# Hybrid attention and convolution layer with product-key experts and gated embedding

A Trainium2 kernel in Tile, and a series of changes to it. Each change is traced through the code, then its result is given.

The first scope projects x into latents (lath, latl) and convolution channels (yT). It then runs 32 attention items in a software pipeline: scores at step s, transposes at s - 2 and values at s - 3, while the generator `fill` feeds latent up-projections, convolution taps and the embedding product into the gaps. Most fp32 products are split into high and low float32r parts and formed with three matmuls by `mm3`, with ScalarE and VectorE making the split. mixh and mixl take the slots of lath and latl and collect the attention half (k 0 to 3) and the convolution half (k 4 to 7) for the output projection, after which product-key routing, dense and gathered experts and a gated head follow. Dependencies between emitted instructions are tracked automatically, so correctness rests on the order of emission, on slot reuse by tag, and on generators having been advanced far enough before their data is read.

## The inputs

The reference program's inputs, by name, type and shape:

~~~text
x: float32 [1, 512, 1024]
p: float32 [1, 1, 512, 256]
positions: int32 [1, 512]
attn_norm: float32 [1, 1024]
w_in: float32 [1, 1024, 1824]
q_norm: float32 [1, 512]
w_uq: float32 [1, 512, 768]
kv_norm: float32 [1, 256]
w_ukv: float32 [1, 256, 1024]
conv_w: float32 [1, 31, 512]
conv_b: float32 [1, 512]
conv_ln_g: float32 [1, 512]
conv_ln_b: float32 [1, 512]
attn_out_norm: float32 [1, 512]
conv_out_norm: float32 [1, 512]
w_out: float32 [1, 1024, 1024]
ffn_norm: float32 [1, 1024]
peer_wq: float32 [1, 1024, 1024]
peer_keys: float32 [1, 8, 2, 128, 64]
peer_u: float32 [1, 16384, 1024]
peer_v: float32 [1, 16384, 1024]
pl_norm: float32 [1, 1024]
pl_gate_w: float32 [1, 1024, 1024]
pl_gate_b: float32 [1, 1024]
pl_proj: float32 [1, 256, 1024]
final_norm: float32 [1024]
~~~

## The kernel

This version passes the check below. Parts that the changes do not touch are left out, as marked.

~~~python
import math
from contextlib import ExitStack
import concourse.bass as bass
import concourse.tile as tile
from concourse import mybir
from concourse.masks import make_identity
from concourse._compat import with_exitstack
F32 = mybir.dt.float32
F32R = mybir.dt.float32r
BF16 = mybir.dt.bfloat16
F16 = mybir.dt.float16
I32 = mybir.dt.int32
U32 = mybir.dt.uint32
AF = mybir.ActivationFunctionType
ALU = mybir.AluOpType
AX = mybir.AxisListType
PSUM = bass.MemoryType.PSUM
DRAM = bass.MemoryType.DRAM
P = 128
T = 512
NT = T // P
D = 1024
KD = D // P
QR = 512
KVR = 256
RP = 32
CC = 512
INW = QR + KVR + RP + 2 * CC
NH = 8
DN = 64
DV = 64
DQ = DN + RP
CK = 31
NK = 128
TOPK = 16
NSL = NH * TOPK
PLE = 256
EPS = 1e-6
NCAND = 80
TD = 3 * P
TCH = 16
NTC = TD // TCH
GCH = 8
RING = 17
AHEAD = 2
RBUF = 3
WBUF = 4
EARLY = 66
SPILL = EARLY - 15
GSC = 32768.0
OCH = 8
OG_ACT = 2
GBUF = 4
G_EARLY = 40
G_FROM = 20
N_ROUTE = 231
CONV_PE = (1,)
TAPS = (9, 7, 7, 0)
FILL = (2.5, 2.0, 1.5, 1.0)
LAG_T = 2
LAG_V = 3
LN_AT = 20
W_PAIR = 4.3
W_SOLO = 1.9
FREQS = [1.0, 0.5623413324356079, 0.3162277638912201, 0.17782793939113617,
# ... lines 66 to 69 left out
TWO_PI = [6.28125, 0.00193023681640625, 5.066394805908203e-06, 3.968374517882012e-09]
INV_2PI = 0.15915493667125702
HALF_PI = 1.5707963705062866
MAGIC = 12582912.0
PI_LIM = 3.1415925
PV = {"attn_norm": (0, 8), "q_norm": (8, 4), "kv_norm": (12, 2), "conv_w": (14, 124),
      "conv_b": (138, 4), "mix_norm": (142, 8), "ffn_norm": (150, 8), "pl_norm": (158, 8)}
NPV = 166
@with_exitstack
def hymba_layer(ctx, tc, x, xT, p_t, pos, pvec, conv_ln_g, conv_ln_b, w_in, w_uq, w_ukv, w_out,
                ffn_norm, peer_wq, keys_t, u_tab, u_t, v_tab, gate_w, gate_b, proj_w, final_norm, out):
    nc = tc.nc
    const = ctx.enter_context(tc.tile_pool(name="const", bufs=1))
    stat = ctx.enter_context(tc.tile_pool(name="stat", bufs=4))
    identf = const.tile([P, P], F32, name="identf")
    make_identity(nc, identf)
    identb = const.tile([P, P], BF16, name="identb")
    nc.vector.tensor_copy(identb, identf)
    maskb = const.tile([P, P], BF16, name="maskb")
    nc.gpsimd.memset(maskb, 0.0)
    nc.gpsimd.affine_select(out=maskb, in_=maskb, pattern=[[-1, P]], compare_op=ALU.is_ge,
                            fill=-1e30, base=0, channel_multiplier=1)
    mhalf = const.tile([P, 1], F32, name="mhalf")
    nc.vector.memset(mhalf, -0.5)
    pv = const.tile([P, NPV], F32, name="pv")
    nc.sync.dma_start(pv, pvec)
    pos_i = const.tile([P, NT], I32, name="pos_i")
    nc.sync.dma_start(pos_i, pos)
    def gain(name, k):
        o, n = PV[name]
        return pv[:, o + k:o + k + 1]
    def rsqrt_mean(ss, n, name):
        v = stat.tile([P, 1], F32, name=name + "_v", tag="rs_v")
        nc.vector.tensor_scalar(v, ss, 1.0 / n, EPS, op0=ALU.mult, op1=ALU.add)
        r = stat.tile([P, 1], F32, name=name + "_r", tag=name)
        nc.gpsimd.tensor_tensor(r, v, mhalf, op=ALU.pow)
        return r
    def sumsq(src, width, junk_pool, name):
        ss = stat.tile([P, 1], F32, name=name, tag="ss")
        junk = junk_pool.tile([P, D], BF16, name="junk", tag="junk", bufs=1)
        nc.scalar.activation(junk[:, :width], src, AF.Square, accum_out=ss)
        return ss
    def split_hi(hi, src, g=None):
        if g is None:
            nc.scalar.activation(hi, src, AF.Copy)
        else:
            nc.scalar.activation(hi, src, AF.Copy, scale=g)
    def split_lo(lo, src, hi, g=None):
        nc.vector.scalar_tensor_tensor(lo, src, 1.0 if g is None else g, hi.bitcast(F32),
                                       op0=ALU.mult, op1=ALU.subtract)
    def split(hi, lo, src, g=None):
        split_hi(hi, src, g)
        split_lo(lo, src, hi, g)
    def mm3(ps, lh, ll, rh, rl, first, last):
        nc.tensor.matmul(ps, lh, rh, start=first, stop=False)
        nc.tensor.matmul(ps, lh, rl, start=False, stop=False)
        nc.tensor.matmul(ps, ll, rh, start=False, stop=last)
    mixp = ctx.enter_context(tc.tile_pool(name="mixp", bufs=1))
    wst = ctx.enter_context(tc.tile_pool(name="wst", bufs=RBUF))
    def rows(w, k, c0, c1):
        return w[k * P:(k + 2) * P, c0:c1].rearrange("(i p) n -> p i n", p=P)
    def wpair(srcs, n, gains):
        r = wst.tile([P, 2, 512], F32, name="wr2", tag="wr")
        hi = wst.tile([P, 2, 512], F32R, name="wh2", tag="wh", bufs=WBUF)
        lo = wst.tile([P, 2, 512], F32R, name="wl2", tag="wl", bufs=WBUF)
        o = 0
        for src in srcs:
            w = src.shape[-1]
            nc.sync.dma_start(r[:, :, o:o + w], src)
            o += w
        if gains is None:
            split(hi[:, :, :n], lo[:, :, :n], r[:, :, :n])
        else:
            for i in range(2):
                split(hi[:, i, :n], lo[:, i, :n], r[:, i, :n], gains[i])
        return hi, lo
    dram = ctx.enter_context(tc.tile_pool(name="dram", bufs=1, space=DRAM))
    ppd = dram.tile([NT, P, D], F32, name="ppd")
    with ExitStack() as fs:
        psp = fs.enter_context(tc.tile_pool(name="psp", bufs=7, space=PSUM))
        psc = fs.enter_context(tc.tile_pool(name="psc", bufs=1, space=PSUM))
        tmp = fs.enter_context(tc.tile_pool(name="tmp", bufs=2))
        mid = fs.enter_context(tc.tile_pool(name="mid", bufs=1))
        def bank():
            return psp.tile([P, 512], F32, name="bank", tag="bank")
        def bank4():
            return bank().rearrange("p (a b) -> p a b", a=4)
        xh = mid.tile([P, KD, T], F32R, name="xh", tag="xh")
        xl = mid.tile([P, KD, T], F32R, name="xl", tag="xl")
        rx = []
        def load_x(k):
            r = wst.tile([P, 2, 512], F32, name="xraw", tag="wr")
            nc.sync.dma_start(r, rows(xT, k, 0, T))
            for i in range(2):
                split(xh[:, k + i], xl[:, k + i], r[:, i])
        def x_stats(t):
            xr = wst.tile([P, D], F32, name="xr", tag="wr")
            nc.sync.dma_start(xr, x[t * P:(t + 1) * P, :])
            rx.append(rsqrt_mean(sumsq(xr, D, tmp, f"ssx{t}"), D, f"rx{t}"))
        waiting = []
        def flush():
            while waiting:
                waiting.pop(0)()
        def project(w, spans, gname, consume, before=None, after=None):
            n = sum(b - a for a, b in spans)
            ps = [bank() for _ in range(NT)]
            for k2 in range(0, KD, 2):
                if before:
                    before(k2)
# ... lines 179 to 187 left out
            for t in range(NT):
                waiting.append(consume(t, ps[t][:, :n]))
        sin_t = mid.tile([P, NT, 16], F32, name="sin_t")
        cos_t = mid.tile([P, NT, 16], F32, name="cos_t")
        def rotary_tables():
            pos_f = mid.tile([P, NT], F32, name="pos_f")
            nc.vector.tensor_copy(pos_f, pos_i)
            ang = mid.tile([P, NT, 16], F32, name="ang")
            for i in range(16):
                nc.vector.tensor_scalar(ang[:, :, i], pos_f, FREQS[i], None, op0=ALU.mult)
            for dst, shift in ((sin_t, 0.0), (cos_t, 0.25)):
                kt = mid.tile([P, NT, 16], F32, name="kt")
# ... lines 200 to 202 left out
                red = mid.tile([P, NT, 16], F32, name="red")
# ... lines 204 to 211 left out
        yT = mid.tile([P, 4, CK - 1 + T], F32, name="yT")
        nc.vector.memset(yT[:, :, :CK - 1], 0.0)
        def use_glu(half):
            def use(t, ps):
                y = tmp.tile([P, 256], F32, name="y", tag="y", bufs=4)
                nc.scalar.activation(y, ps[:, 256:], AF.Sigmoid, scale=rx[t])
                nc.vector.scalar_tensor_tensor(y, ps[:, :256], rx[t], y, op0=ALU.mult, op1=ALU.mult)
                def turn():
                    pt = bank4()
                    for c in range(2):
                        nc.tensor.transpose(pt[:, c], y[:, c * P:(c + 1) * P], identf)
                    nc.scalar.activation(yT[:, 2 * half:2 * half + 2, CK - 1 + t * P:CK - 1 + (t + 1) * P],
                                         pt[:, :2], AF.Copy)
                return turn
            return use
        cacc = mid.tile([P, 4, T], F32, name="cacc")
        def tap(c, j):
            o = PV["conv_w"][0] + c * CK + j
            return pv[:, o:o + 1]
# ... lines 231 to 243 left out
        def conv_pe():
            for c in CONV_PE:
                yh = mid.tile([P, CK - 1 + T], F32R, name="yh", tag="yh")
                yl = mid.tile([P, CK - 1 + T], F32R, name="yl", tag="yl")
                split(yh, yl, yT[:, c])
                ps = psc.tile([P, T], F32, name="cps", tag="cps")
                for j in range(CK):
                    dh = tmp.tile([P, P], F32R, name="dh", tag="dh", bufs=3)
                    dl = tmp.tile([P, P], F32R, name="dl", tag="dl", bufs=3)
                    split(dh, dl, identf, tap(c, j))
                    mm3(ps, dh, dl, yh[:, j:j + T], yl[:, j:j + T], j == 0, j == CK - 1)
                    yield 0.64
                nc.scalar.activation(cacc[:, c], ps, AF.Identity, bias=gain("conv_b", c))
        conv = conv_dve()
        def taps(n):
            for _ in range(n):
                next(conv, None)
        kpe = mid.tile([P, NT, RP], F32, name="kpe")
        rq, rkv = {}, {}
        lath = mixp.tile([P, KD, T], F32R, name="lath", tag="mixh")
        latl = mixp.tile([P, KD, T], F32R, name="latl", tag="mixl")
        def use_kv(t, ps):
            kvf = tmp.tile([P, KVR], F32, name="kvf", tag="y", bufs=4)
            nc.scalar.activation(kvf, ps[:, :KVR], AF.Copy, scale=rx[t])
            nc.vector.tensor_scalar(kpe[:, t], ps[:, KVR:], rx[t], None, op0=ALU.mult)
            def turn():
                rkv[t] = rsqrt_mean(sumsq(kvf, KVR, tmp, "sskv"), KVR, f"rkv{t}")
                pt = bank4()
                for c in range(2):
                    nc.tensor.transpose(pt[:, c], kvf[:, c * P:(c + 1) * P], identf)
                split(lath[:, 4:6, t * P:(t + 1) * P], latl[:, 4:6, t * P:(t + 1) * P], pt[:, :2])
            return turn
        def use_q(t, ps):
            qf = tmp.tile([P, QR], F32, name="qf", tag="f512", bufs=4)
            nc.scalar.activation(qf, ps, AF.Copy, scale=rx[t])
            def turn():
                rq[t] = rsqrt_mean(sumsq(qf, QR, tmp, "ssq"), QR, f"rq{t}")
                pt = bank4()
                for c in range(4):
                    nc.tensor.transpose(pt[:, c], qf[:, c * P:(c + 1) * P], identf)
                split(lath[:, 0:4, t * P:(t + 1) * P], latl[:, 0:4, t * P:(t + 1) * P], pt)
            return turn
        A0 = QR + KVR + RP
        def glu_spans(half):
            c0 = A0 + half * 256
            return [(c0, c0 + 256), (c0 + CC, c0 + CC + 256)]
# ... lines 290 to 294 left out
        def rotate(dst, src, scale, t, heads):
            if scale is None:
                s = src
            else:
                s = tmp.tile([P, NH, RP], F32, name="rsrc", tag="rsrc")
# ... lines 300 to 303 left out
            m = tmp.tile([P, NH, 16], F32, name="rm", tag="rm")
            m = m[:, :heads]
            m2 = tmp.tile([P, NH, 16], F32, name="rm2", tag="rm2")
# ... lines 307 to 314 left out
        def tr_heads(src, h0, dst, t):
            pt = bank4()
            for j in range(4):
                nc.tensor.transpose(pt[:DQ, j], src[:, j], identf)
            nc.scalar.activation(dst[:DQ, h0:h0 + 4, t * P:(t + 1) * P], pt[:DQ], AF.Copy)
        kT = mid.tile([P, NH, T], F32, name="kT", tag="xh")
        vhl = mid.tile([P, NT, NH, 2, DV], F32R, name="vhl")
        kro = mid.tile([P, NT, RP], F32, name="kro")
        for t in range(NT):
            rotate(kro[:, t:t + 1], kpe[:, t:t + 1], None, t, 1)
        qT = mid.tile([P, NH, T], F32, name="qT", tag="xl")
        def use_ukv(c, t, ps):
            kf = tmp.tile([P, 4, DQ], F32, name="kf", tag="kf")
            nc.vector.tensor_copy(kf[:, :, DN:], kro[:, t:t + 1].to_broadcast([P, 4, RP]))
            pr = ps.rearrange("p (h d) -> p h d", h=4)
            nc.scalar.activation(kf[:, :, :DN], pr[:, :, :DN], AF.Copy, scale=rkv[t])
            vh = vhl[:, t, c * 4:c * 4 + 4, 0]
            nc.scalar.activation(vh, pr[:, :, DN:], AF.Copy, scale=rkv[t])
            nc.vector.scalar_tensor_tensor(vhl[:, t, c * 4:c * 4 + 4, 1], pr[:, :, DN:], rkv[t],
                                           vh.bitcast(F32), op0=ALU.mult, op1=ALU.subtract)
            return lambda: tr_heads(kf, c * 4, kT, t)
        def use_uq(c, t, ps):
            qs = tmp.tile([P, 4, DQ], F32, name="qs", tag="kf")
            pr = ps.rearrange("p (h d) -> p h d", h=4)
            nc.scalar.activation(qs[:, :, :DN], pr[:, :, :DN], AF.Copy, scale=rq[t])
            rotate(qs[:, :, DN:], pr[:, :, DN:], rq[t], t, 4)
            return lambda: tr_heads(qs, c * 4, qT, t)
        made = set()
        def units(c):
            for kind, w, kn, n, gname, ko, use in (("kv", w_ukv, 2, 512, "kv_norm", 4, use_ukv),
                                                   ("q", w_uq, 4, 384, "q_norm", 0, use_uq)):
                ws = [wpair([rows(w, k, c * n, c * n + n)], n, [gain(gname, k), gain(gname, k + 1)])
                      for k in range(0, kn, 2)]
                for t in range(NT):
                    ps = bank()[:, :n]
                    for k in range(kn):
                        hi, lo = ws[k // 2]
                        mm3(ps, lath[:, ko + k, t * P:(t + 1) * P], latl[:, ko + k, t * P:(t + 1) * P],
                            hi[:, k % 2, :n], lo[:, k % 2, :n], k == 0, k == kn - 1)
                    turn = use(c, t, ps)
                    flush()
                    waiting.extend((turn, lambda key=(kind, c, t): made.add(key)))
                    if t == NT - 1 and kind == "q":
                        flush()
                    yield kn * n * 3 / 2400
        scale = DQ ** -0.5
        def tr_split(src, hi, lo, t):
            pt = bank4()
            for c in range(4):
                nc.tensor.transpose(pt[:, c], src[:, c * P:(c + 1) * P], identf)
            split(hi[:, :, t * P:(t + 1) * P], lo[:, :, t * P:(t + 1) * P], pt)
        lng = mid.tile([P, CC], F32, name="lng")
        lnb = mid.tile([P, CC], F32, name="lnb")
        nc.sync.dma_start(lng, conv_ln_g.partition_broadcast(P))
        nc.sync.dma_start(lnb, conv_ln_b.partition_broadcast(P))
        def conv_branch(t):
            ct = bank4()
            for c in range(4):
                nc.tensor.transpose(ct[:, c], cacc[:, c, t * P:(t + 1) * P], identf)
            cf = ct.rearrange("p a b -> p (a b)")
            bs = stat.tile([P, 6], F32, name="bs", tag="bs")
            nc.vector.bn_stats(bs, cf)
            ba = stat.tile([P, 2], F32, name="ba", tag="ba")
            nc.vector.bn_aggr(ba, bs)
            rl = rsqrt_mean(ba[:, 1:2], 1, "rl")
            yield
            cn = tmp.tile([P, CC], F32, name="cn", tag="cn", bufs=3)
            nc.vector.tensor_scalar(cn, cf, ba[:, 0:1], rl, op0=ALU.subtract, op1=ALU.mult)
            nc.vector.tensor_tensor(cn, cn, lng, op=ALU.mult)
            nc.vector.tensor_tensor(cn, cn, lnb, op=ALU.add)
            th = tmp.tile([P, CC], F32, name="th", tag="junk", bufs=1)
            nc.scalar.activation(th, cn, AF.Tanh, scale=0.5)
            yield
            nc.vector.scalar_tensor_tensor(cn, th, 1.0, cn, op0=ALU.add, op1=ALU.mult)
            rc = rsqrt_mean(sumsq(cn, CC, tmp, "ssc"), 4 * CC, "rc")
            yield
            nc.vector.tensor_scalar(cn, cn, rc, 0.5, op0=ALU.mult, op1=ALU.mult)
            yield
            yield cn
        atts = {}
        def att_scores(t, h):
            nk = (t + 1) * P
            sp = bank()
            nc.tensor.matmul(sp[:, :nk], qT[:DQ, h, t * P:(t + 1) * P], kT[:DQ, h, :nk], start=True, stop=False)
            nc.tensor.matmul(sp[:, t * P:nk], identb, maskb, start=False, stop=True)
            mx = stat.tile([P, 1], F32, name="mx", tag="mx")
            nc.vector.tensor_reduce(mx, sp[:, :nk], axis=AX.X, op=ALU.max)
            nc.vector.tensor_scalar(mx, mx, -scale, None, op0=ALU.mult)
            pr = tmp.tile([P, 512], F32, name="prob", tag="f512", bufs=4)
            sm = stat.tile([P, 1], F32, name="sm", tag="sm")
            nc.scalar.activation(pr[:, :nk], sp[:, :nk], AF.Exp, bias=mx, scale=scale, accum_out=sm)
            rs = stat.tile([P, 1], F32, name="rs", tag="rs", bufs=6)
            nc.vector.reciprocal(rs, sm)
            return pr, rs
        def att_transpose(t, h, pr):
            pt = bank4()
            for j in range(t + 1):
                nc.tensor.transpose(pt[:, j], pr[:, j * P:(j + 1) * P], identf)
            ph = tmp.tile([P, 4, P], F32R, name="ph", tag="ph", bufs=3)
            pl = tmp.tile([P, 4, P], F32R, name="pl", tag="pl", bufs=3)
            split(ph[:, :t + 1], pl[:, :t + 1], pt[:, :t + 1])
            return ph, pl
        def att_values(t, h, ph, pl, rs):
            if t not in atts:
                atts[t] = tmp.tile([P, NH, DV], F32, name="att", tag="att", bufs=4)
            att = atts[t]
            av = bank()[:, :2 * DV].rearrange("p (a d) -> p a d", a=2)
            for j in range(t + 1):
                nc.tensor.matmul(av.rearrange("p a d -> p (a d)"), ph[:, j],
                                 vhl[:, j, h].rearrange("p a d -> p (a d)"), start=j == 0, stop=False)
                nc.tensor.matmul(av[:, 0], pl[:, j], vhl[:, j, h, 0], start=False, stop=j == t)
            nc.scalar.activation(att[:, h], av[:, 0], AF.Copy, scale=rs)
            nc.vector.scalar_tensor_tensor(att[:, h], av[:, 1], rs, att[:, h], op0=ALU.mult, op1=ALU.add)
            if h == NH - 1:
                af = att.rearrange("p h d -> p (h d)")
                ra = rsqrt_mean(sumsq(af, CC, tmp, "ssa"), CC, "ra")
                nc.vector.tensor_scalar(af, af, ra, None, op0=ALU.mult)
        def embedding():
            pth, ptl = wpair([rows(p_t, 0, 0, T)], T, None)
            for n in range(2):
                hi, lo = wpair([rows(proj_w, 0, n * 512, n * 512 + 512)], 512, None)
                for t in range(NT):
                    ps = bank()
                    for k in range(2):
                        mm3(ps, pth[:, k, t * P:(t + 1) * P], ptl[:, k, t * P:(t + 1) * P], hi[:, k], lo[:, k],
                            k == 0, k == 1)
                    po = tmp.tile([P, 512], F32, name="po", tag="cn", bufs=3)
                    nc.scalar.activation(po, ps, AF.Copy)
                    nc.sync.dma_start(ppd[t, :, n * 512:n * 512 + 512], po)
                    yield 1.28
        def filler():
            yield from units(0)
            yield from units(1)
            yield from conv_pe()
            made.add("conv")
            yield from embedding()
        fill = filler()
        items = [(t, h) for c in range(2) for t in range(NT) for h in range(c * 4, c * 4 + 4)]
        n_it = len(items)
        soft, tran = {}, {}
        branch = [(t, conv_branch(t)) for t in range(NT)]
        credit = 0.0
        def norm_step():
            if not branch:
                return False
            cn = next(branch[0][1])
            if cn is not None:
                tr_split(cn, mixh[:, 4:8], mixl[:, 4:8], branch.pop(0)[0])
            return True
        for s in range(n_it + 7):
            if s < n_it:
                t, h = items[s]
                while ("q", h // 4, t) not in made:
                    next(fill)
                soft[s] = att_scores(t, h)
            if 0 <= s - LAG_T < n_it:
                tran[s - LAG_T] = att_transpose(*items[s - LAG_T], soft[s - LAG_T][0])
            credit += FILL[items[s][0]] if s < n_it else 0.0
            while credit > 0:
                w = next(fill, None)
                if w is None:
                    break
                credit -= w
            taps(TAPS[3])
            if 0 <= s - LAG_V < n_it:
                i = s - LAG_V
                att_values(*items[i], *tran.pop(i), soft.pop(i)[1])
            if s == LN_AT:
                while "conv" not in made:
                    next(fill)
                for _ in conv:
                    pass
                mixh = mixp.tile([P, KD, T], F32R, name="mixh", tag="mixh")
                mixl = mixp.tile([P, KD, T], F32R, name="mixl", tag="mixl")
            if s >= LN_AT:
                norm_step()
            if 0 <= s - LAG_V - 3 < n_it and items[s - LAG_V - 3][1] == NH - 1:
                t = items[s - LAG_V - 3][0]
                tr_split(atts.pop(t).rearrange("p h d -> p (h d)"), mixh[:, 0:4], mixl[:, 0:4], t)
        for _ in fill:
            pass
        while norm_step():
            pass
    hpool = ctx.enter_context(tc.tile_pool(name="hpool", bufs=1))
    acc0 = hpool.tile([P, D], F32, name="acc0")
    xn0 = hpool.tile([P, D], F32, name="xn0")
    hd = dram.tile([NT, P, D], F32, name="hd")
    gd = dram.tile([NTC, P, NK, TCH], F32, name="gd")
    ad = dram.tile([SPILL, P, TD], F32, name="ad")
    pidx = hpool.tile([P, NSL], I32, name="pidx")
    pg0 = hpool.tile([P, NSL], F32, name="pg0")
    xnh = mixp.tile([P, KD, T], F32R, name="xnh", tag="mixh")
    xnl = mixp.tile([P, KD, T], F32R, name="xnl", tag="mixl")
    dense = ExitStack()
    ps_a = dense.enter_context(tc.tile_pool(name="ps_a", bufs=2, space=PSUM))
    s8 = ExitStack()
    s8p = s8.enter_context(tc.tile_pool(name="s8p", bufs=4, side="right"))
    sc = [s8p.tile([P, 2 * NH, NK], F32, name=f"sc{t}", tag="s8") for t in range(NT)]
    with ExitStack() as fs:
        ps_mm = fs.enter_context(tc.tile_pool(name="ps_mm", bufs=4, space=PSUM))
        ps_tr = fs.enter_context(tc.tile_pool(name="ps_tr", bufs=2, space=PSUM))
        tmp = fs.enter_context(tc.tile_pool(name="tmp", bufs=2))
        mid = fs.enter_context(tc.tile_pool(name="mid", bufs=1))
        h1 = [acc0] + [mid.tile([P, D], F32, name=f"h1_{t}") for t in range(1, NT)]
        for t in range(NT):
            nc.sync.dma_start(h1[t], x[t * P:(t + 1) * P, :])
        for n in range(2):
            cs = slice(n * 512, (n + 1) * 512)
            ps = [ps_mm.tile([P, 512], F32, name="ops", tag="mm") for _ in range(NT)]
            for k2 in range(0, KD, 2):
                hi, lo = wpair([rows(w_out, k2, n * 512, n * 512 + 512)], 512,
                               [gain("mix_norm", k) for k in (k2, k2 + 1)])
                for i in range(2):
                    k = k2 + i
                    for t in range(NT):
                        mm3(ps[t], mixh[:, k, t * P:(t + 1) * P], mixl[:, k, t * P:(t + 1) * P], hi[:, i], lo[:, i],
                            k == 0, k == KD - 1)
            for t in range(NT):
                nc.vector.tensor_tensor(h1[t][:, cs], ps[t], h1[t][:, cs], op=ALU.add)
        fng = mid.tile([P, D], F32, name="fng")
        nc.sync.dma_start(fng, ffn_norm.partition_broadcast(P))
        for t in range(NT):
            if t:
                nc.sync.dma_start(hd[t], h1[t])
            rf = rsqrt_mean(sumsq(h1[t], D, tmp, "ssf"), D, "rf")
            xt = tmp.tile([P, D], F32, name="xt", tag="xt") if t else xn0
            nc.vector.scalar_tensor_tensor(xt, h1[t], rf, fng, op0=ALU.mult, op1=ALU.mult)
            for g in range(2):
                pt = ps_tr.tile([P, 4, P], F32, name="ttr", tag="tr")
                for c in range(4):
                    nc.tensor.transpose(pt[:, c], xt[:, (g * 4 + c) * P:(g * 4 + c + 1) * P], identf)
                split(xnh[:, g * 4:g * 4 + 4, t * P:(t + 1) * P], xnl[:, g * 4:g * 4 + 4, t * P:(t + 1) * P], pt)
        for g in range(2):
            kraw = mid.tile([P, 4, 2 * NK], F32, name="kraw", tag="kraw")
            nc.vector.memset(kraw, 0.0)
            nc.sync.dma_start(kraw[0:64, :, 0:NK], keys_t[0][:, g * 4:g * 4 + 4])
            nc.sync.dma_start(kraw[64:128, :, NK:], keys_t[1][:, g * 4:g * 4 + 4])
            kbh = mid.tile([P, 4, 2 * NK], F32R, name="kbh", tag="kbh")
            kbl = mid.tile([P, 4, 2 * NK], F32R, name="kbl", tag="kbl")
            split(kbh, kbl, kraw)
            qTh = mid.tile([P, 4, T], F32R, name="pqh", tag="pqh")
            qTl = mid.tile([P, 4, T], F32R, name="pql", tag="pql")
            ps = [ps_mm.tile([P, 512], F32, name="qps", tag="mm") for _ in range(4)]
            for k2 in range(0, KD, 2):
                hi, lo = wpair([rows(peer_wq, k2, g * 512, g * 512 + 512)], 512, None)
                for i in range(2):
                    k = k2 + i
                    for j in range(4):
                        mm3(ps[j], hi[:, i, j * P:(j + 1) * P], lo[:, i, j * P:(j + 1) * P], xnh[:, k], xnl[:, k],
                            k == 0, k == KD - 1)
            for j in range(4):
                split(qTh[:, j], qTl[:, j], ps[j])
            for t in (1, 2, 3, 0):
                for j in range(0, 4, 2):
                    h = g * 4 + j
                    ps = ps_mm.tile([P, 512], F32, name="sps", tag="mm")
                    for i in range(2):
                        mm3(ps[:, i * 256:(i + 1) * 256], qTh[:, j + i, t * P:(t + 1) * P],
                            qTl[:, j + i, t * P:(t + 1) * P], kbh[:, j + i], kbl[:, j + i], True, True)
                    nc.scalar.activation(sc[t][:, 2 * h:2 * h + 4].rearrange("p a n -> p (a n)"), ps, AF.Copy)
    acts = {}
    actp = dense.enter_context(tc.tile_pool(name="actp", bufs=RING))
    ready = {}
    def stage(key, src, shape):
        r = wst.tile(shape, F32, name="tr", tag="wr")
        nc.sync.dma_start(r, src)
        hi = wst.tile(shape, F32R, name="th", tag="wh", bufs=WBUF)
        lo = wst.tile(shape, F32R, name="tl", tag="wl", bufs=WBUF)
        split(hi, lo, r)
        ready[key] = (hi, lo)
    def prep_act(e):
        if ("A", e) not in ready:
            stage(("A", e), u_t[e], [P, KD, P])
    def dense_act(e):
        hi, lo = ready.pop(("A", e))
        ps = ps_a.tile([P, TD], F32, name="aps", tag="a")
        for k in range(KD):
            mm3(ps, hi[:, k], lo[:, k], xnh[:, k, P:], xnl[:, k, P:], k == 0, k == KD - 1)
        a = actp.tile([P, TD], F32, name="act", tag="act")
        nc.scalar.activation(a, ps, AF.Gelu)
        if e < SPILL:
            nc.sync.dma_start(ad[e], a)
        else:
            acts[e] = a
    gat = dense.enter_context(tc.tile_pool(name="gat", bufs=GBUF))
    gact = gat.tile([P, NSL], F32, name="gact", bufs=1)
    def gathered():
        for s in range(NSL):
            g = gat.tile([P, D], F32, name="gu", tag="g")
            nc.gpsimd.indirect_dma_start(out=g, out_offset=None, in_=u_tab,
                                         in_offset=bass.IndirectOffsetOnAxis(ap=pidx[:, s:s + 1], axis=0))
            junk = gat.tile([P, D], BF16, name="gj", tag="gj", bufs=1)
# ... lines 607 to 612 left out
        for s in range(NSL):
            g = gat.tile([P, D], F32, name="gv", tag="g")
# ... lines 615 to 619 left out
    with ExitStack() as fs:
        ps_g = fs.enter_context(tc.tile_pool(name="ps_g", bufs=4, space=PSUM))
        ps_tr = fs.enter_context(tc.tile_pool(name="ps_tr", bufs=2, space=PSUM))
        tmp = fs.enter_context(tc.tile_pool(name="tmp", bufs=1))
        ohp = fs.enter_context(tc.tile_pool(name="ohp", bufs=2))
        mid = fs.enter_context(tc.tile_pool(name="mid", bufs=1))
        iok = mid.tile([P, NK, OCH], F16, name="iok")
        nc.gpsimd.iota(iok, pattern=[[1, NK], [0, OCH]], base=0, channel_multiplier=0,
                       allow_small_or_imprecise_dtypes=True)
        def topk(t):
            s = sc[t]
            tv = tmp.tile([P, NH, 2, TOPK], F32, name="tv", tag="tv")
            ti = tmp.tile([P, NH, 2, TOPK], U32, name="ti", tag="ti")
# ... lines 633 to 641 left out
            cand = tmp.tile([P, NH, NCAND], F32, name="cand", tag="cand")
# ... lines 643 to 649 left out
            bv = tmp.tile([P, NH, TOPK], F32, name="bv", tag="bv")
            bp = tmp.tile([P, NH, TOPK], U32, name="bp", tag="bp")
# ... lines 652 to 659 left out
            ge = tmp.tile([P, NH, TOPK], F32, name="ge", tag="ge")
            nc.vector.tensor_tensor(ge, bv, bv[:, :, 0:1].to_broadcast([P, NH, TOPK]), op=ALU.subtract)
            nc.scalar.activation(ge, ge, AF.Exp)
            gs = stat.tile([P, NH], F32, name="gs", tag="gs")
            nc.vector.tensor_reduce(gs, ge, axis=AX.X, op=ALU.add)
            nc.vector.reciprocal(gs, gs)
            pg = pg0 if t == 0 else tmp.tile([P, NSL], F32, name="pg", tag="pg")
# ... lines 667 to 670 left out
            s3 = tmp.tile([P, NSL], I32, name="s3", tag="s3")
            l3 = tmp.tile([P, NSL], I32, name="l3", tag="l3")
            nc.vector.tensor_scalar(s3, bpf, 3, None, op0=ALU.logical_shift_right)
            nc.vector.tensor_scalar(l3, bpf, 7, None, op0=ALU.bitwise_and)
            s3f = tmp.tile([P, NSL], F32, name="s3f", tag="s3f")
            aa = tmp.tile([P, NSL], BF16, name="aa", tag="aa")
            bb = tmp.tile([P, NSL], BF16, name="bb", tag="bb")
            t1 = tmp.tile([P, NSL], F32, name="t1", tag="t1")
# ... lines 679 to 681 left out
            t2 = tmp.tile([P, NSL], F32, name="t2", tag="t2")
            nc.vector.tensor_scalar(t2, s3, 1.0, 8.0, op0=ALU.is_equal, op1=ALU.mult)
            nc.vector.tensor_tensor(bb, t1, t2, op=ALU.add)
            tib = tmp.tile([P, NH, 2, TOPK], BF16, name="tib", tag="tib")
            nc.vector.tensor_copy(tib, ti)
            sel = tmp.tile([P, 2, NSL], F32, name="sel", tag="sel")
            for c, ab in ((0, aa), (1, bb)):
                for j0, w in ((0, 8), (8, 16)):
                    oh = tmp.tile([P, TOPK, NH, 8], BF16, name="oh", tag="oh")
# ... lines 691 to 705 left out
            pt = ps_tr.tile([P, 4, P], F32, name="str", tag="tr")
# ... lines 707 to 709 left out
            ids = ohp.tile([P, 2, P], F16, name="ids", tag="ids")
            nc.vector.tensor_copy(ids, pt[:, 0:2])
            gh = ohp.tile([P, P], F16, name="gh", tag="gh")
            gl = ohp.tile([P, P], F16, name="gl", tag="gl")
            gs = ohp.tile([P, P], F32, name="gsc", tag="gsc")
# ... lines 715 to 718 left out
            for c in range(P // TCH):
                stg = s8p.tile([P, NK, TCH], F32, name="stg", tag="s8")
                for c0 in range(0, TCH, OCH):
                    cs = slice(c * TCH + c0, c * TCH + c0 + OCH)
                    o1 = ohp.tile([P, NK, OCH], F16, name="o1", tag="o1")
                    o2 = ohp.tile([P, NK, OCH], F16, name="o2", tag="o2")
                    og = ohp.tile([P, 2, NK, OCH], F16, name="og", tag="og")
                    def bc(a, o=0):
                        return a[:, cs][:, o:].unsqueeze(1).to_broadcast([P, NK, OCH - o])
# ... lines 728 to 736 left out
                    for q in range(0, OCH, 4):
                        gp = ps_g.tile([P, 4, NK], F32, name="gp", tag="gp")
# ... lines 739 to 744 left out
        def route():
            for t in (0, 1, 2, 3):
                yield from topk(t)
# ... lines 748 to 765 left out
    with ExitStack() as fs:
        wv = fs.enter_context(tc.tile_pool(name="wv", bufs=2))
        cfp = fs.enter_context(tc.tile_pool(name="cfp", bufs=2))
        vst = ExitStack()
        ps_v = vst.enter_context(tc.tile_pool(name="ps_v", bufs=1, space=PSUM))
        vps = [[ps_v.tile([P, 512], F32, name=f"vps{b}{n}") for n in range(2)] for b in range(3)]
        gch = {}
        def load_gates(c):
            gch[c] = cfp.tile([P, NTC, GCH, TCH], F32, name="gch", tag="gch")
            nc.sync.dma_start(gch[c].rearrange("p c n t -> p c (n t)"),
                              gd[:, :, c * GCH:(c + 1) * GCH, :].rearrange("c p n t -> p c (n t)"))
        def prep_out(e):
            stage(("V", e), v_tab.rearrange("(a b) d -> b a d", b=NK)[e], [P, D])
            if e < SPILL:
                a = cfp.tile([P, TD], F32, name="aback", tag="aback")
# ... lines 781 to 784 left out
            cf = cfp.tile([P, TD], F32, name="cf", tag="cf")
            nc.vector.tensor_tensor(cf.rearrange("p (c t) -> p c t", t=TCH), a.rearrange("p (c t) -> p c t", t=TCH),
                                    gch[c][:, :, e % GCH], op=ALU.mult)
            ch = cfp.tile([P, TD], F32R, name="ch", tag="ch", bufs=WBUF)
            cl = cfp.tile([P, TD], F32R, name="cl", tag="cl", bufs=WBUF)
            split(ch, cl, cf)
            ready["C", e] = (ch, cl)
        def dense_out(e, first, last):
            hi, lo = ready.pop(("V", e))
            ch, cl = ready.pop(("C", e))
            for b in range(3):
                bs = slice(b * P, (b + 1) * P)
                for n in range(2):
                    cs = slice(n * 512, (n + 1) * 512)
                    mm3(vps[b][n], ch[:, bs], cl[:, bs], hi[:, cs], lo[:, cs], first, last)
# ... lines 800 to 803 left out
        def background(w):
            nonlocal ngat, spent
            spent += w
            want = G_EARLY + spent / total * (2 * NSL - G_EARLY)
            while ngat < 2 * NSL and ngat < want:
                next(gu, None)
                ngat += 1
# ... lines 811 to 816 left out
        def prep(u):
            kind, i = u
            if kind == "A":
                prep_act(i)
                return
            if i % GCH == 1 and i + GCH < NK:
                load_gates(order[i + GCH] // GCH)
            prep_out(order[i])
# ... lines 825 to 837 left out
        hs_h = mixp.tile([P, KD, T], F32R, name="hs_h", tag="mixh")
        hs_l = mixp.tile([P, KD, T], F32R, name="hs_l", tag="mixl")
        hrow = [acc0]
        for b in range(3):
            ht = gat.tile([P, D], F32, name="ht", tag="g")
            nc.sync.dma_start(ht, hd[b + 1])
            hrow.append(ht)
        def head(t, pool, tag):
            r = rsqrt_mean(sumsq(hrow[t], D, gat, "ssp"), D, "rp")
            hs = gat.tile([P, D], F32, name="hs", tag="hs", bufs=1)
            nc.vector.tensor_scalar(hs, hrow[t], r, None, op0=ALU.mult)
            for g in range(2):
                pt = pool.tile([P, 512], F32, name="hst", tag=tag).rearrange("p (a b) -> p a b", a=4)
                for c in range(4):
                    nc.tensor.transpose(pt[:, c], hs[:, (g * 4 + c) * P:(g * 4 + c + 1) * P], identf)
                split(hs_h[:, g * 4:g * 4 + 4, t * P:(t + 1) * P], hs_l[:, g * 4:g * 4 + 4, t * P:(t + 1) * P], pt)
        def gate_weights(n):
            return [wpair([rows(gate_w, k, n * 512, n * 512 + 512)], 512,
                          [gain("pl_norm", k), gain("pl_norm", k + 1)]) for k in range(0, KD, 2)]
        def gate_mm(ps, t, k, w):
            hi, lo = w[k // 2]
            mm3(ps, hs_h[:, k, t * P:(t + 1) * P], hs_l[:, k, t * P:(t + 1) * P], hi[:, k % 2], lo[:, k % 2],
                k == 0, k == KD - 1)
        head(0, ps_a, "a")
        g0 = []
        for n in range(2):
            ps = ps_a.tile([P, 512], F32, name="g0", tag="a")
# ... lines 865 to 873 left out
        with ExitStack() as ts:
            ps_t = ts.enter_context(tc.tile_pool(name="ps_t", bufs=6, space=PSUM))
            tail = ts.enter_context(tc.tile_pool(name="tail", bufs=1))
            gb = tail.tile([P, D], F32, name="gb")
            nc.sync.dma_start(gb, gate_b.partition_broadcast(P))
            fg = tail.tile([P, D], F32, name="fg")
# ... lines 880 to 882 left out
            def finish(t, n, ps):
                cs = slice(n * 512, (n + 1) * 512)
                pq = wv.tile([P, 512], F32, name="pq", tag="pq")
                nc.sync.dma_start(pq, ppd[t, :, cs])
                gt = wv.tile([P, 512], F32, name="gt", tag="gt")
# ... lines 888 to 898 left out
            ps = [ps_t.tile([P, 512], F32, name="gps", tag="t") for _ in range(3)]
# ... lines 900 to 906 left out
            for t in range(1, NT):
                pl = ps_t.tile([P, 512], F32, name="gpl", tag="t")
# ... lines 909 to 912 left out
def kernel(x, p, positions, attn_norm, w_in, q_norm, w_uq, kv_norm, w_ukv, conv_w, conv_b, conv_ln_g,
# ... lines 914 to 918 left out
    def A(v):
        return np.ascontiguousarray(np.asarray(v))
    def cols(v, n):
        return np.asarray(v).reshape(n, P).T
# ... lines 923 to 940 left out
    for name, v in ins.items():
        a = A(v)
        arrays["in_" + name] = a
        args.append(nc.dram_tensor("in_" + name, a.shape, mybir.dt.from_np(a.dtype), kind="ExternalInput").ap())
    args.append(nc.dram_tensor("out_y", (T, D), F32, kind="ExternalOutput").ap())
# ... lines 946 to 950 left out
~~~

## The check

Each version is built for the chip and then run in the instruction-level simulator with its race detector on. The run must end, and the outputs must be finite and agree with the reference within bounds. A version can fail by a data race (a PSUM bank conflict among them), a semaphore race, a deadlock, NaN or inf, wrong values, a read of memory that it has not written, or a refusal by the build. The simulator fills memory that was never written with NaN and refuses most reads of bytes that still belong to an earlier tile. Tile gives a tile its slot at its first write; tiles of one tag take their slots in the order in which the code first writes them, while other ready work may be reordered; a deadlock over slots is found when the kernel is built.

## Change 1, to the kernel above

This one passes the check and is taken as given; a later change starts from it.

~~~diff
--- before.py
+++ after.py
@@ -454,6 +454,24 @@
         soft, tran = {}, {}
         branch = [(t, conv_branch(t)) for t in range(NT)]
         credit = 0.0
+        def out_weights(k2, n):
+            return wpair([rows(w_out, k2, n * 512, n * 512 + 512)], 512, [gain("mix_norm", k2), gain("mix_norm", k2 + 1)])
+        def out_mm(ps, t, k, w, first, last):
+            mm3(ps, mixh[:, k, t * P:(t + 1) * P], mixl[:, k, t * P:(t + 1) * P], w[0][:, k % 2], w[1][:, k % 2],
+                first, last)
+        first_half = []
+        def out_half():
+            first_half.extend(bank() for _ in range(NT))
+            for k2 in (4, 6, 0, 2):
+                if k2 == 0:
+                    yield
+                w = out_weights(k2, 0)
+                for k in (k2, k2 + 1):
+                    for t in range(NT):
+                        out_mm(first_half[t], t, k, w, k == 4, k == 3)
+                    if k2 >= 4:
+                        yield
+        out_first = out_half()
         def norm_step():
             if not branch:
                 return False
~~~

## Change 2, on top of change 1

~~~diff
--- before.py
+++ after.py
@@ -145,6 +145,8 @@
         return hi, lo
     dram = ctx.enter_context(tc.tile_pool(name="dram", bufs=1, space=DRAM))
     ppd = dram.tile([NT, P, D], F32, name="ppd")
+    hd = dram.tile([NT, P, D], F32, name="hd")
+    xd = dram.tile([P, D], F32, name="xd")
     with ExitStack() as fs:
         psp = fs.enter_context(tc.tile_pool(name="psp", bufs=7, space=PSUM))
         psc = fs.enter_context(tc.tile_pool(name="psc", bufs=1, space=PSUM))
@@ -506,23 +508,63 @@
                 mixl = mixp.tile([P, KD, T], F32R, name="mixl", tag="mixl")
             if s >= LN_AT:
                 norm_step()
+            if s >= n_it and not branch:
+                next(out_first, None)
+            if s == n_it + LAG_V:
+                h1 = mid.tile([P, NT, D], F32, name="h1", tag="vhl")
+                nc.sync.dma_start(h1, x.rearrange("(t p) d -> p t d", p=P))
             if 0 <= s - LAG_V - 3 < n_it and items[s - LAG_V - 3][1] == NH - 1:
                 t = items[s - LAG_V - 3][0]
                 tr_split(atts.pop(t).rearrange("p h d -> p (h d)"), mixh[:, 0:4], mixl[:, 0:4], t)
+        while norm_step():
+            pass
+        for _ in out_first:
+            pass
+        for t in range(NT):
+            nc.vector.tensor_tensor(h1[:, t, :512], first_half[t], h1[:, t, :512], op=ALU.add)
+        fng = mid.tile([P, D], F32, name="fng", tag="yT")
+        nc.sync.dma_start(fng, ffn_norm.partition_broadcast(P))
+        ps = [bank() for _ in range(NT)]
+        for k2 in (0, 2):
+            w = out_weights(k2, 1)
+            for k in (k2, k2 + 1):
+                for t in range(NT):
+                    out_mm(ps[t], t, k, w, k == 0, False)
+        ws = {k2: out_weights(k2, 1) for k2 in (4, 6)}
+        xnh, xnl = mixh, mixl
+        xt = mid.tile([P, NT, D], F32, name="xt", tag="xh")
+        def normed(t):
+            nc.vector.tensor_tensor(h1[:, t, 512:], ps[t], h1[:, t, 512:], op=ALU.add)
+            nc.sync.dma_start(hd[t], h1[:, t])
+            rf = rsqrt_mean(sumsq(h1[:, t], D, tmp, "ssf"), D, "rf")
+            nc.vector.scalar_tensor_tensor(xt[:, t], h1[:, t], rf, fng, op0=ALU.mult, op1=ALU.mult)
+            if t == 0:
+                nc.sync.dma_start(xd, xt[:, t])
+        def turned(t):
+            for g in range(2):
+                pt = bank4()
+                for c in range(4):
+                    nc.tensor.transpose(pt[:, c], xt[:, t, (g * 4 + c) * P:(g * 4 + c + 1) * P], identf)
+                split(xnh[:, g * 4:g * 4 + 4, t * P:(t + 1) * P], xnl[:, g * 4:g * 4 + 4, t * P:(t + 1) * P], pt)
+        for t in range(NT):
+            for k in range(4, KD):
+                out_mm(ps[t], t, k, ws[k // 2 * 2], False, k == KD - 1)
+            normed(t)
+            if t >= 2:
+                turned(t - 2)
         for _ in fill:
             pass
-        while norm_step():
-            pass
+        for t in (2, 3):
+            turned(t)
     hpool = ctx.enter_context(tc.tile_pool(name="hpool", bufs=1))
     acc0 = hpool.tile([P, D], F32, name="acc0")
     xn0 = hpool.tile([P, D], F32, name="xn0")
-    hd = dram.tile([NT, P, D], F32, name="hd")
     gd = dram.tile([NTC, P, NK, TCH], F32, name="gd")
     ad = dram.tile([SPILL, P, TD], F32, name="ad")
     pidx = hpool.tile([P, NSL], I32, name="pidx")
     pg0 = hpool.tile([P, NSL], F32, name="pg0")
-    xnh = mixp.tile([P, KD, T], F32R, name="xnh", tag="mixh")
-    xnl = mixp.tile([P, KD, T], F32R, name="xnl", tag="mixl")
+    nc.sync.dma_start(acc0, hd[0])
+    nc.sync.dma_start(xn0, xd)
     dense = ExitStack()
     ps_a = dense.enter_context(tc.tile_pool(name="ps_a", bufs=2, space=PSUM))
     s8 = ExitStack()
@@ -530,38 +572,7 @@
     sc = [s8p.tile([P, 2 * NH, NK], F32, name=f"sc{t}", tag="s8") for t in range(NT)]
     with ExitStack() as fs:
         ps_mm = fs.enter_context(tc.tile_pool(name="ps_mm", bufs=4, space=PSUM))
-        ps_tr = fs.enter_context(tc.tile_pool(name="ps_tr", bufs=2, space=PSUM))
-        tmp = fs.enter_context(tc.tile_pool(name="tmp", bufs=2))
         mid = fs.enter_context(tc.tile_pool(name="mid", bufs=1))
-        h1 = [acc0] + [mid.tile([P, D], F32, name=f"h1_{t}") for t in range(1, NT)]
-        for t in range(NT):
-            nc.sync.dma_start(h1[t], x[t * P:(t + 1) * P, :])
-        for n in range(2):
-            cs = slice(n * 512, (n + 1) * 512)
-            ps = [ps_mm.tile([P, 512], F32, name="ops", tag="mm") for _ in range(NT)]
-            for k2 in range(0, KD, 2):
-                hi, lo = wpair([rows(w_out, k2, n * 512, n * 512 + 512)], 512,
-                               [gain("mix_norm", k) for k in (k2, k2 + 1)])
-                for i in range(2):
-                    k = k2 + i
-                    for t in range(NT):
-                        mm3(ps[t], mixh[:, k, t * P:(t + 1) * P], mixl[:, k, t * P:(t + 1) * P], hi[:, i], lo[:, i],
-                            k == 0, k == KD - 1)
-            for t in range(NT):
-                nc.vector.tensor_tensor(h1[t][:, cs], ps[t], h1[t][:, cs], op=ALU.add)
-        fng = mid.tile([P, D], F32, name="fng")
-        nc.sync.dma_start(fng, ffn_norm.partition_broadcast(P))
-        for t in range(NT):
-            if t:
-                nc.sync.dma_start(hd[t], h1[t])
-            rf = rsqrt_mean(sumsq(h1[t], D, tmp, "ssf"), D, "rf")
-            xt = tmp.tile([P, D], F32, name="xt", tag="xt") if t else xn0
-            nc.vector.scalar_tensor_tensor(xt, h1[t], rf, fng, op0=ALU.mult, op1=ALU.mult)
-            for g in range(2):
-                pt = ps_tr.tile([P, 4, P], F32, name="ttr", tag="tr")
-                for c in range(4):
-                    nc.tensor.transpose(pt[:, c], xt[:, (g * 4 + c) * P:(g * 4 + c + 1) * P], identf)
-                split(xnh[:, g * 4:g * 4 + 4, t * P:(t + 1) * P], xnl[:, g * 4:g * 4 + 4, t * P:(t + 1) * P], pt)
         for g in range(2):
             kraw = mid.tile([P, 4, 2 * NK], F32, name="kraw", tag="kraw")
             nc.vector.memset(kraw, 0.0)
~~~

The change moves the output projection, residual add and FFN norm into the first scope, reusing mixh and mixl as xnh and xnl, with hd and xd carrying rows out. Two things are to be checked: whether turned(t) overwrites mixh and mixl columns only after every out_mm read of them, and whether h1, fng and xt take the vhl, yT and xh slots after their last readers.

`turned(t)` writes all eight k of column block t of mixh and mixl, and `out_mm(ps, t, k, ...)` reads only block t. Its reads are k 0 to 7 for the first half, ended by `for _ in out_first`, then k 0 to 3 for the second half, then k 4 to 7 in pass t of the last loop. `turned(t - 2)` follows in passes 2 and 3, and blocks 2 and 3 are turned after the loop, so every overwrite stands behind its reads. The reads find data: steps 20 to 38 hold 19 of the 20 `norm_step()` calls that four branches need, so out_half starts after the loop, past the last attention `tr_split` at s = 37.

`att_values` last reads vhl at s = 34, and h1 is loaded at s = 35. The convolutions that read yT are drained at s = 20, and fng is loaded after the loop. kT, the previous holder of tag xh, is last read by `att_scores` at s = 31, before `normed` writes xt. The adds empty first_half's four banks before `ps` is written.

Verdict: it passes the check.

Result: the version passed the check.

## Change 3, on top of change 2

~~~diff
--- before.py
+++ after.py
@@ -55,11 +55,12 @@
 G_FROM = 20
 N_ROUTE = 231
 CONV_PE = (1,)
-TAPS = (9, 7, 7, 0)
-FILL = (2.5, 2.0, 1.5, 1.0)
+TAPS = (6, 2, 6, 2)
+FILL = (2, 2, 1.5, 1.5, 1, 1, 1, 1)
 LAG_T = 2
 LAG_V = 3
 LN_AT = 20
+LN_EVERY = 2
 W_PAIR = 4.3
 W_SOLO = 1.9
 FREQS = [1.0, 0.5623413324356079, 0.3162277638912201, 0.17782793939113617,
@@ -474,13 +475,16 @@
                     if k2 >= 4:
                         yield
         out_first = out_half()
-        def norm_step():
-            if not branch:
-                return False
-            cn = next(branch[0][1])
-            if cn is not None:
-                tr_split(cn, mixh[:, 4:8], mixl[:, 4:8], branch.pop(0)[0])
-            return True
+        active = []
+        def norm_step(start):
+            if branch and start:
+                active.append(branch.pop(0))
+            for it in list(active):
+                cn = next(it[1])
+                if cn is not None:
+                    tr_split(cn, mixh[:, 4:8], mixl[:, 4:8], it[0])
+                    active.remove(it)
+            return bool(active)
         for s in range(n_it + 7):
             if s < n_it:
                 t, h = items[s]
@@ -507,8 +511,8 @@
                 mixh = mixp.tile([P, KD, T], F32R, name="mixh", tag="mixh")
                 mixl = mixp.tile([P, KD, T], F32R, name="mixl", tag="mixl")
             if s >= LN_AT:
-                norm_step()
-            if s >= n_it and not branch:
+                norm_step((s - LN_AT) % LN_EVERY == 0)
+            if n_it <= s < n_it + 4 and not branch and not active:
                 next(out_first, None)
             if s == n_it + LAG_V:
                 h1 = mid.tile([P, NT, D], F32, name="h1", tag="vhl")
@@ -516,7 +520,7 @@
             if 0 <= s - LAG_V - 3 < n_it and items[s - LAG_V - 3][1] == NH - 1:
                 t = items[s - LAG_V - 3][0]
                 tr_split(atts.pop(t).rearrange("p h d -> p (h d)"), mixh[:, 0:4], mixl[:, 0:4], t)
-        while norm_step():
+        while norm_step(True):
             pass
         for _ in out_first:
             pass
~~~

The change retunes TAPS and FILL, lets several conv_branch generators run at once, one started every LN_EVERY steps, and advances out_first only in the four steps from n_it. Two things are to be checked: whether overlapping branches can share the cn, junk and bank slots without a cyclic wait, and whether out_half reads mixh[:, 0:4] only after the last attention tr_split has written it.

A branch writes cn in its second advance, and `tr_split` reads it after the fifth. Branches start at s = 20, 22, 24 and 26, so cn is held over steps 21–24, 23–26, 25–28 and 27–30. That is two of three slots, and the third serves embedding's po, whose one reader is the DMA on the next line. th is written in the second advance and read in the third, so no two th meet in the single junk slot. The Square of `att_values` at s = 22 and 26 falls between such a pair and waits for a read that needs only cn and th. ct holds a bank over two advances, one branch at a time.

branch is empty from s = 26 and active from s = 30, so out_first advances at s = 32 to 35. out_half yields after k = 4, 5, 6 and 7, and of mixh and mixl these four advances read only k 4 to 7, complete at s = 30. k 0 to 3 are emitted by `for _ in out_first` after the loop, past the last attention `tr_split` at s = 37.

Verdict: it passes the check.

Result: the version passed the check.

## Change 4, on top of change 2

~~~diff
--- before.py
+++ after.py
@@ -55,11 +55,12 @@
 G_FROM = 20
 N_ROUTE = 231
 CONV_PE = (1,)
-TAPS = (9, 7, 7, 0)
-FILL = (2.5, 2.0, 1.5, 1.0)
+TAPS = (5, 2, 5, 3)
+FILL = (1.5, 1.5, 1.5, 1.5, 1.5, 1.5, 1.5, 1.5)
 LAG_T = 2
 LAG_V = 3
-LN_AT = 20
+LN_AT = 16
+LN_EVERY = 3
 W_PAIR = 4.3
 W_SOLO = 1.9
 FREQS = [1.0, 0.5623413324356079, 0.3162277638912201, 0.17782793939113617,
@@ -474,13 +475,16 @@
                     if k2 >= 4:
                         yield
         out_first = out_half()
-        def norm_step():
-            if not branch:
-                return False
-            cn = next(branch[0][1])
-            if cn is not None:
-                tr_split(cn, mixh[:, 4:8], mixl[:, 4:8], branch.pop(0)[0])
-            return True
+        active = []
+        def norm_step(start):
+            if branch and start:
+                active.append(branch.pop(0))
+            for it in list(active):
+                cn = next(it[1])
+                if cn is not None:
+                    tr_split(cn, mixh[:, 4:8], mixl[:, 4:8], it[0])
+                    active.remove(it)
+            return bool(active)
         for s in range(n_it + 7):
             if s < n_it:
                 t, h = items[s]
@@ -489,7 +493,7 @@
                 soft[s] = att_scores(t, h)
             if 0 <= s - LAG_T < n_it:
                 tran[s - LAG_T] = att_transpose(*items[s - LAG_T], soft[s - LAG_T][0])
-            credit += FILL[items[s][0]] if s < n_it else 0.0
+            credit += FILL[s // 4] if s < n_it else 0.0
             while credit > 0:
                 w = next(fill, None)
                 if w is None:
@@ -507,8 +511,8 @@
                 mixh = mixp.tile([P, KD, T], F32R, name="mixh", tag="mixh")
                 mixl = mixp.tile([P, KD, T], F32R, name="mixl", tag="mixl")
             if s >= LN_AT:
-                norm_step()
-            if s >= n_it and not branch:
+                norm_step((s - LN_AT) % LN_EVERY == 0)
+            if s >= n_it and not branch and not active:
                 next(out_first, None)
             if s == n_it + LAG_V:
                 h1 = mid.tile([P, NT, D], F32, name="h1", tag="vhl")
@@ -516,7 +520,7 @@
             if 0 <= s - LAG_V - 3 < n_it and items[s - LAG_V - 3][1] == NH - 1:
                 t = items[s - LAG_V - 3][0]
                 tr_split(atts.pop(t).rearrange("p h d -> p (h d)"), mixh[:, 0:4], mixl[:, 0:4], t)
-        while norm_step():
+        while norm_step(True):
             pass
         for _ in out_first:
             pass
~~~

The change retunes TAPS and FILL, indexes FILL by s // 4, sets LN_AT to 16, overlaps conv_branch generators every three steps, and advances out_first once branch and active are empty. Two things are to be checked: whether lath and latl have no reader left when mixh and mixl take their slots, and whether out_half reads mixh[:, 0:4] only after tr_split has written every block.

`while "conv" not in made` at s = 16 advances fill past `units(0)`, `units(1)` and `conv_pe()`. Every `mm3` that reads lath or latl is therefore emitted before mixh and mixl are created, and their first write comes at s = 20, with the first branch's fifth advance. No reader of the latents is left.

Branches start at s = 16, 19, 22 and 25 and end at s = 20, 23, 26 and 29, so both lists are empty at s = 32 and `next(out_first, None)` runs in every step from 32 to 38. Advances at s = 32 to 35 emit k = 4, 5, 6 and 7. The one at s = 36 stops at `if k2 == 0: yield`. The one at s = 37 has no further yield and emits k 0 to 3 for all four t.

The attention `tr_split` for t = 3 needs s - 6 = 31, so it is also in step 37, but below that `next`. The matmuls for t = 3 read `mixh[:, 0:4]` columns 384 to 511 before anything has written them. The slot there still holds lath's bytes, and a chip would multiply those stale latents.

Verdict: it reads memory that it has not written, or goes out of bounds.

Result: the version read memory that it had not written, or went out of bounds.

~~~text
RuntimeError: Attempt to read data for sbuf tensor mixh_2156 (id: 392) accessed memory that's potentially conflicting with
  - lath_110 (line 266, id: 19)
~~~

## Change 5, on top of change 2

~~~diff
--- before.py
+++ after.py
@@ -55,11 +55,12 @@
 G_FROM = 20
 N_ROUTE = 231
 CONV_PE = (1,)
-TAPS = (9, 7, 7, 0)
-FILL = (2.5, 2.0, 1.5, 1.0)
+TAPS = (5, 2, 5, 3)
+FILL = (1.5, 1.5, 1.5, 1.5, 1.5, 1.5, 1.5, 1.5)
 LAG_T = 2
 LAG_V = 3
-LN_AT = 20
+LN_AT = 16
+LN_EVERY = 3
 W_PAIR = 4.3
 W_SOLO = 1.9
 FREQS = [1.0, 0.5623413324356079, 0.3162277638912201, 0.17782793939113617,
@@ -474,13 +475,16 @@
                     if k2 >= 4:
                         yield
         out_first = out_half()
-        def norm_step():
-            if not branch:
-                return False
-            cn = next(branch[0][1])
-            if cn is not None:
-                tr_split(cn, mixh[:, 4:8], mixl[:, 4:8], branch.pop(0)[0])
-            return True
+        active = []
+        def norm_step(start):
+            if branch and start:
+                active.append(branch.pop(0))
+            for it in list(active):
+                cn = next(it[1])
+                if cn is not None:
+                    tr_split(cn, mixh[:, 4:8], mixl[:, 4:8], it[0])
+                    active.remove(it)
+            return bool(active)
         for s in range(n_it + 7):
             if s < n_it:
                 t, h = items[s]
@@ -489,7 +493,7 @@
                 soft[s] = att_scores(t, h)
             if 0 <= s - LAG_T < n_it:
                 tran[s - LAG_T] = att_transpose(*items[s - LAG_T], soft[s - LAG_T][0])
-            credit += FILL[items[s][0]] if s < n_it else 0.0
+            credit += FILL[s // 4] if s < n_it else 0.0
             while credit > 0:
                 w = next(fill, None)
                 if w is None:
@@ -507,8 +511,8 @@
                 mixh = mixp.tile([P, KD, T], F32R, name="mixh", tag="mixh")
                 mixl = mixp.tile([P, KD, T], F32R, name="mixl", tag="mixl")
             if s >= LN_AT:
-                norm_step()
-            if s >= n_it and not branch:
+                norm_step((s - LN_AT) % LN_EVERY == 0)
+            if n_it <= s < n_it + 4 and not branch and not active:
                 next(out_first, None)
             if s == n_it + LAG_V:
                 h1 = mid.tile([P, NT, D], F32, name="h1", tag="vhl")
@@ -516,7 +520,7 @@
             if 0 <= s - LAG_V - 3 < n_it and items[s - LAG_V - 3][1] == NH - 1:
                 t = items[s - LAG_V - 3][0]
                 tr_split(atts.pop(t).rearrange("p h d -> p (h d)"), mixh[:, 0:4], mixl[:, 0:4], t)
-        while norm_step():
+        while norm_step(True):
             pass
         for _ in out_first:
             pass
~~~

The change retunes TAPS and FILL, sets LN_AT to 16, overlaps conv_branch generators every three steps, and advances out_first only in the four steps from n_it. Two things are to be checked: whether those four advances stop short of the mixh[:, 0:4] reads that need the last attention tr_split, and whether lath and latl have no reader left when mixh and mixl take their slots.

Branches start at s = 16, 19, 22 and 25, and each takes five advances, so `mixh[:, 4:8]` is complete for the four blocks at s = 20, 23, 26 and 29. Both lists are empty at s = 32, and the condition `n_it <= s < n_it + 4` admits s = 32, 33, 34 and 35. out_half yields after each of k = 4, 5, 6 and 7, so the four advances use up exactly those and touch nothing of `mixh[:, 0:4]`. The attention `tr_split` fills that half at s = 25, 29, 33 and 37. k 0 to 3 are emitted by `for _ in out_first`, below the loop that ends at s = 38, so every block has its write in front of its read.

Once the splits in the `turn` functions have filled them, lath and latl are read only by the `mm3` in `units`. At s = 16 `while "conv" not in made` runs fill until `conv_pe()` has returned, and both `units` come before it in `filler`. The first write to mixh is the `tr_split` at s = 20, so it takes the slot after the last latent read.

Verdict: it passes the check.

Result: the version passed the check.

## Change 6, on top of change 2

~~~diff
--- before.py
+++ after.py
@@ -55,8 +55,8 @@
 G_FROM = 20
 N_ROUTE = 231
 CONV_PE = (1,)
-TAPS = (9, 7, 7, 0)
-FILL = (2.5, 2.0, 1.5, 1.0)
+TAPS = (5, 2, 5, 3)
+FILL = (1.5, 1.5, 1.5, 1.5)
 LAG_T = 2
 LAG_V = 3
 LN_AT = 20
@@ -559,6 +559,7 @@
     hpool = ctx.enter_context(tc.tile_pool(name="hpool", bufs=1))
     acc0 = hpool.tile([P, D], F32, name="acc0")
     xn0 = hpool.tile([P, D], F32, name="xn0")
+    hd = dram.tile([NT, P, D], F32, name="hd")
     gd = dram.tile([NTC, P, NK, TCH], F32, name="gd")
     ad = dram.tile([SPILL, P, TD], F32, name="ad")
     pidx = hpool.tile([P, NSL], I32, name="pidx")
~~~

The change sets new TAPS and FILL values and adds a second allocation of hd in the dram pool, after the first scope. Two things are to be checked: whether conv and fill are still emitted as far as each consumer needs under the new rates, and whether the hd read into acc0 and hrow is the tile that normed wrote.

`att_scores(t, h)` stands behind `while ("q", h // 4, t) not in made: next(fill)`, which emits whatever units are missing at any rate. At s = 20 `while "conv" not in made` and `for _ in conv: pass` finish conv_pe and all taps above the first `norm_step()`, and `for _ in fill: pass` after the loop empties the rest. The new values of TAPS and FILL move work but leave none out.

The first hd is made next to ppd. `normed(t)` is called four times inside the first scope, while the name still holds that tile, and `nc.sync.dma_start(hd[t], h1[:, t])` stores every block there. The added line then binds hd to a second DRAM tile, and no printed line stores into it.

The next use of the name is `nc.sync.dma_start(acc0, hd[0])`, which loads a whole [128, 1024] block that was never written, held as NaN by the simulator. The loads of `hd[b + 1]` into hrow have the same defect but come much later. On a chip the residual rows would be whatever that memory held.

Verdict: it produces NaN or inf.

Result: the version produced NaN or inf.

~~~text
NonfiniteError: hd_3257 has 131072 nan elements, 100%
~~~

## Change 7, on top of change 2

~~~diff
--- before.py
+++ after.py
@@ -55,8 +55,8 @@
 G_FROM = 20
 N_ROUTE = 231
 CONV_PE = (1,)
-TAPS = (9, 7, 7, 0)
-FILL = (2.5, 2.0, 1.5, 1.0)
+TAPS = (5, 2, 5, 3)
+FILL = (1.5, 1.5, 1.5, 1.5)
 LAG_T = 2
 LAG_V = 3
 LN_AT = 20
~~~

The change sets new TAPS and FILL values, so conv taps and filler work are spread differently over the projections and the attention steps. Two things are to be checked: whether every tap and conv_pe result is in cacc before conv_branch reads it, and whether units and embedding are emitted early enough that the slots of lath, latl and the weight tiles are released to later users.

At s = 20 `while "conv" not in made` advances fill until `conv_pe()` has returned, which is after its activation into `cacc[:, c]`. `for _ in conv: pass` then emits every tap that `taps(TAPS[3])`, now three a step, has left. The first `norm_step()`, whose branch transposes cacc, stands below both in the same step, so the rates cannot leave a tap behind.

Step 0 emits six units uncharged to reach `("q", 0, 0)`. The other ten cost 16.64 and, at 1.5 a step, are out at s = 9, long before mixh's first write at s = 24 takes the slot of lath. 24 of the 31 conv_pe steps are out by credit at s = 20. The forced loop adds the last seven and one embedding block, and the other seven blocks, 1.28 each, are out at s = 26. embedding uses three wh and three wl tiles of four. None is still open for `out_weights`: steps 20 to 38 hold 19 of the 20 `norm_step()` calls needed, so out_first begins after the loop.

Verdict: it passes the check.

Result: the version passed the check.

## Change 8, to the kernel above

~~~diff
--- before.py
+++ after.py
@@ -353,10 +353,13 @@
                             hi[:, k % 2, :n], lo[:, k % 2, :n], k == 0, k == kn - 1)
                     turn = use(c, t, ps)
                     flush()
-                    waiting.extend((turn, lambda key=(kind, c, t): made.add(key)))
+                    waiting.append(turn)
                     if t == NT - 1 and kind == "q":
                         flush()
+                    made.add((kind, c, t))
                     yield kn * n * 3 / 2400
+        mixh = mixp.tile([P, KD, T], F32R, name="mixh", tag="mixh")
+        mixl = mixp.tile([P, KD, T], F32R, name="mixl", tag="mixl")
         scale = DQ ** -0.5
         def tr_split(src, hi, lo, t):
             pt = bank4()
~~~

The change adds each unit's key to made directly instead of through waiting, and allocates mixh and mixl once more after units. Two things are to be checked: whether the additional mixh and mixl tiles leave the shared slots to lath and latl until their last read, and whether a key in made still implies that tr_heads has written the qT block att_scores reads.

The added mixh and mixl tiles share tags with lath and latl, but a tile gets its slot at its first write and nothing writes these two. The names are bound again at `if s == LN_AT:`, s = 20, before `norm_step()` or the attention `tr_split` uses them. lath and latl keep their slots for the reads in `units`.

A unit runs `turn = use(c, t, ps)`, then `flush()`, then `waiting.append(turn)`. Its own turn, for "q" the `tr_heads` that writes qT, is therefore emitted only by the next unit's flush or, for t = 3 of "q", by the flush that follows. The new `made.add((kind, c, t))` does not wait for the next unit's flush.

At s = 0 the loop on `("q", 0, 0)` advances fill five times: four kv units and the first q unit. The fifth flushes the last kv turn, leaves `tr_heads(qs, 0, qT, 0)` in waiting, adds the key and yields. `att_scores(0, 0)` then emits its matmul on `qT[:DQ, 0, 0:128]`. qT has no write at all yet, and the slot of tag xl still holds the low part of x, so the first scores are read from a dead tile.

Verdict: it reads memory that it has not written, or goes out of bounds.

Result: the version read memory that it had not written, or went out of bounds.

~~~text
RuntimeError: Attempt to read data for sbuf tensor qT_999 (id: 142) accessed memory that's potentially conflicting with
  - xl_101 (line 158, id: 13)
~~~
